# A change to a kernel

A Trainium2 kernel in raw Bass. Each change is traced through the code before it is run; then its result is given, and at the end why.

## The inputs

From the reference program:

~~~python
D_MODEL = 1024
BATCH = 1
SEQ = 256
DEPTH = 1
POOL_WINDOWS = (2, 4, 8, 16)
POOL_WIDTH = D_MODEL // 2
POOL_GROUP = POOL_WIDTH // len(POOL_WINDOWS)
HEAD_DIM = 64
N_HEADS = (D_MODEL // 2) // HEAD_DIM
N_KV_HEADS = 2
ATTN_WIDTH = N_HEADS * HEAD_DIM
KV_WIDTH = N_KV_HEADS * HEAD_DIM
WINDOW = 128
BLOCK = 128
ROPE_THETA = 500000.0
ROT_DIM = HEAD_DIM // 4
MIX_WIDTH = POOL_WIDTH + ATTN_WIDTH
IN_WIDTH = POOL_WIDTH + ATTN_WIDTH + 2 * KV_WIDTH
D_FF = 2816
EPS = 1e-6
NEG_INF = -1e30
CHUNK = 64
Q_BLOCK = 128
N_MEM = 256
SSD_HEADS = 16
SSD_HEAD_DIM = 64
SSD_D_INNER = SSD_HEADS * SSD_HEAD_DIM
SSD_GROUPS = 4
SSD_STATE = 128
SSD_CONV = 4
SSD_XBC = SSD_D_INNER + 2 * SSD_GROUPS * SSD_STATE
MLA_HEADS = 16
MLA_Q_RANK = 384
MLA_KV_RANK = 256
MLA_NOPE = 64
MLA_ROPE = 32
MLA_V = 64
ROPE_THETA_2 = 10000.0
MIX_WIDTH_2 = SSD_D_INNER + MLA_HEADS * MLA_V
IN_SSD = SSD_D_INNER + SSD_XBC + SSD_HEADS
IN_MLA = MLA_Q_RANK + MLA_KV_RANK + MLA_ROPE
MEM_HEADS = 4
def setup_inputs(seed=0):
    out = dict(first_inputs(seed))
    for name, value in second_inputs(seed + 1).items():
        if name != "x":
            out[name + "_2"] = value
    return out
def setup_inputs(seed=0):
    import zlib
    import numpy as np
    out = dict(_drawn_inputs(seed))
    spreads = {}
    factors = {'sinks': 5.391,
     'ffn2_post': 3.181,
     'norm_mix_w_2': 4.384,
     'ssd_conv_b_2': 8.0,
     'ssd_norm_w_2': 6.729,
     'mla_q_norm_w_2': 8.0,
     'mla_kv_norm_w_2': 8.0,
     'norm_memx_w_2': 8.0,
     'norm_mem_w_2': 8.0,
     'norm_ffn_w_2': 6.183,
     'ffn_conv_b_2': 26.319,
     'norm_final_w_2': 22.069,
     'ssd_d_2': 24.293}
    for name, (base, spread) in spreads.items():
        noise = np.random.default_rng([zlib.crc32(name.encode()), seed]).standard_normal(out[name].shape)
        drawn = base * np.exp(spread * noise) if base else spread * noise
        out[name] = __import__('jax').numpy.asarray(drawn.astype(out[name].dtype))
    for name, factor in factors.items():
        out[name] = (out[name] * factor).astype(out[name].dtype)
    return out
~~~

## The kernel

This version passes the check below. Parts that the changes do not touch are left out, as marked.

~~~python
from contextlib import ExitStack
import numpy as np
import concourse.bass as bass
from concourse import mybir
F32 = mybir.dt.float32
F32R = mybir.dt.float32r
BF16 = mybir.dt.bfloat16
I32 = mybir.dt.int32
ACT = mybir.ActivationFunctionType
ALU = mybir.AluOpType
AX = mybir.AxisListType
P = 128
TT = 2
# ... lines 14 to 25 left out
MH, NOPE, ROPE, MV = 16, 64, 32, 64
# ... lines 27 to 34 left out
NCH = DFF // FC
RING = 3
UW = 2048
# ... lines 38 to 44 left out
UNITS = _n
SPARE = {}
# ... lines 47 to 49 left out
HOME = {u: SPARE.get(u, (u - sum(v < u for v in SPARE)) % RING) for u in range(UNITS)}
HOME_BEFORE = {u: max((v for v in range(u) if HOME[v] == HOME[u]), default=None) for u in range(UNITS)}
# ... lines 52 to 54 left out
NIDX = {n: i for i, (n, _) in enumerate(NORMS)}
# ... lines 56 to 90 left out
def constants():
# ... lines 92 to 97 left out
    for g, w in enumerate(POOL_WINDOWS):
        m = ((t[:, None] <= t[None, :]) & (t[:, None] > t[None, :] - w)) / np.minimum(t + 1, w)[None, :]
        m = m - np.eye(S)
        at = C_BAND + g * 384
# ... lines 102 to 114 left out
def two_blocks(nc, a, consts, mla_rows, out):
    with ExitStack() as ctx:
        def sb(name, shape, dt=F32):
            return ctx.enter_context(nc.sbuf_tensor(name, shape, dt))
        def sem(name):
            return ctx.enter_context(nc.semaphore(name))
        raw = [sb(f"raw{i}", [P, UW]) for i in range(RING)]
        w_hi = [sb(f"w_hi{i}", [P, UW], F32R) for i in range(RING)]
        w_lo = [sb(f"w_lo{i}", [P, UW], F32R) for i in range(RING)]
# ... lines 124 to 127 left out
        hT_hi = sb("hT_hi", [P, 2, S], F32R)
        hT_lo = sb("hT_lo", [P, 2, S], F32R)
# ... lines 130 to 159 left out
        rec = sb("rec", [P, 2, TT, 4])
        conv_now = sb("conv_now", [P, 8, 2])
        k_rope = sb("k_rope", [P, TT, ROPE])
        sm = sb("sm", [P, 12, TT * SH])
        (mx3, neg3, sum3, rec3) = (sb(n, [P, MEMH * TT]) for n in ("mx3", "neg3", "sum3", "rec3"))
        with ExitStack() as under_arena:
            under_arena.enter_context(nc.sbuf_tensor("below_end_hT", [P, 4096], F32))
            end_hi = under_arena.enter_context(nc.sbuf_tensor("end_hi", [P, 2, S], F32R))
            end_lo = under_arena.enter_context(nc.sbuf_tensor("end_lo", [P, 2, S], F32R))
            under_arena.enter_context(nc.sbuf_tensor("below_spare", [P, 10592 - 4096 - 4 * S], F32))
            for i in range(2):
                w_hi.append(under_arena.enter_context(nc.sbuf_tensor(f"spare_hi{i}", [P, UW], F32R)))
                w_lo.append(under_arena.enter_context(nc.sbuf_tensor(f"spare_lo{i}", [P, UW], F32R)))
        arena = sb("arena", [P, 18784])
        def view(at, *dims):
            v = arena[:, at:at + int(np.prod(dims))]
            if len(dims) == 2:
                return v.rearrange("p (a b) -> p a b", a=dims[0])
            if len(dims) == 3:
                return v.rearrange("p (a b c) -> p a b c", a=dims[0], b=dims[1])
            return v
        rows = view(0, 4, P)
        act_in = view(0, TT, 512)
        u_s = view(0, 4, S)
        r_row = view(3072, S)
        diag = view(3328, TT, P)
        ones = view(3584, P)
        conv_y = view(1024, 4, S)
        silu_g = view(2048, 2, 256)
        act_s = view(2560, 2, 256)
        z1 = view(0, TT, 1280)
        qT1 = view(2560, 4, S)
        kT1 = view(3584, S)
        dT = view(3840, 4, S)
        pool_y = view(4864, TT, PW)
        o1 = view(5888, TT, PW)
        prob1 = [view(6912 + i * 512, 512) for i in range(2)]
        probT1 = [view(at, 512) for at in (7936, 9728)]
        w_pool_sb = view(8704, 4, P)
        pool_scale = view(9216, 512)
        zg = view(0, TT, D)
        tail = view(2048, TT, TAILW)
        xbcT = view(3424, 16, S)
        xbc_in = [view(7520 + i * 1024, TT, 512) for i in range(2)]
        xs_tok = view(7520, TT, D)
        conv_x = view(9568, 4, S)
        xdt = view(9568, TT, D)
        steps = view(11616, SH, P)
        decay = [view(13664 + i * 512, 4, P) for i in range(2)]
        cbm = view(14688, SG, 3 * P)
        y_ssd = view(16224, TT, D)
        qT2 = view(0, MH, S)
        rope_tmp = [view(7520 + 512 * i, TT, MH, ROT2 // 2) for i in range(4)]
        q_tok = view(4448, TT, MH, QK)
        o2T = view(7520, KT, S)
        k_tok = view(9568, TT, MH, QK)
        v_tok = view(12640, TT, MH * MV)
        kT2 = view(14688, MH, S)
        kT3 = view(4096, KT, S)
        v3 = view(6144, TT, D)
        qT3 = view(8192, KT, S)
        prob3 = [view(2048 + i * 512, 512) for i in range(2)]
        probT3 = [view(3072 + i * 512, 512) for i in range(2)]
        def prob(gi):
            return view(4448 + gi % 2 * 1536, 1536)
        def prob_T(gi):
            return view(9568 + gi % 2 * 1536, 1536)
        ps = ctx.enter_context(nc.psum_tensor("ps", [P, 8, 512], F32))
        dn = ps[:, 4:8, :].rearrange("p (t h) n -> p t (h n)", t=TT)
        y_banks = ps[:, 6:8, :].rearrange("p b n -> p (b n)")
        sums_of = lambda name: ssq_mla if name == "mla" else ssq
        factors_of = lambda name: rstd_mla if name == "mla" else rstd
        def banks(b, n):
            return ps[:, b:b + n, :].rearrange("p b n -> p (b n)")
        ident = cst[:, C_ID:C_ID + P]
        tri = cst[:, C_TRI:C_TRI + P]
        later = cst[:, C_GT:C_GT + P]
        ident_n = lambda n: cst[0:n, C_ID:C_ID + n]
        def bc(ap, n):
            return ap.unsqueeze(ap.ndim).broadcast_to(list(ap.shape) + [n])
        def bh(ap, n):
            return ap.unsqueeze(1).broadcast_to([ap.shape[0], n] + list(ap.shape[1:]))
        weights_in = [sem(f"weights_in{i}") for i in range(RING)]
        (rounded, resid, unit_used) = map(sem, ("rounded", "resid", "unit_used"))
        x_in = [sem(f"x_in{t}") for t in range(TT)]
        (small_in, pos_in, ident_in, rows_in, gain_in, mem_in, mask_rows_in, out_written) = map(sem, (
            "small_in", "pos_in", "ident_in", "rows_in", "gain_in", "mem_in", "mask_rows_in", "out_written"))
        (cols_ps, cols_ready, consts_bf, half_ready, exp_warm) = map(sem, (
            "cols_ps", "cols_ready", "consts_bf", "half_ready", "exp_warm"))
        (ang_ready, trig_ready) = map(sem, ("ang_ready", "trig_ready"))
        (ssq_done, rstd_done, scaled, xt_ps, xt_hi, xt_lo) = map(sem, (
            "ssq_done", "rstd_done", "scaled", "xt_ps", "xt_hi", "xt_lo"))
        (gu_ps, silu_done, s_ready, hT_ps, hT_hi_done, hT_lo_done) = map(sem, (
            "gu_ps", "silu_done", "s_ready", "hT_ps", "hT_hi_done", "hT_lo_done"))
        (end_hT_ps, end_hT_hi, end_hT_lo, half_done) = map(sem, (
            "end_hT_ps", "end_hT_hi", "end_hT_lo", "half_done"))
        first_in = sem("first_in")
        (first_rounded, first_resid) = map(sem, ("first_rounded", "first_resid"))
        (last_hi, last_lo, out_act, out_dve) = map(sem, (
            "last_hi", "last_lo", "out_act", "out_dve"))
        gain_done = sem("gain_done")
        (diag_ready, r_ps, r_ready, uT_ps, up_ready) = map(sem, (
            "diag_ready", "r_ps", "r_ready", "uT_ps", "up_ready"))
        (u_ready, taps_ready, tap2, tap1, tap0, conv_silu, conv_s) = map(sem, (
            "u_ready", "taps_ready", "tap2", "tap1", "tap0", "conv_silu", "conv_s"))
        (post_ssq_done, post_sum_done, post_rstd_done, post_t, x_half, x_ready) = map(sem, (
            "post_ssq_done", "post_sum_done", "post_rstd_done", "post_t", "x_half", "x_ready"))
        (z1_act, z1_dve, pool_half, dT_ps, dT_ready, pool_ps, pool_ready) = map(sem, (
            "z1_act", "z1_dve", "pool_half", "dT_ps", "dT_ready", "pool_ps", "pool_ready"))
        (rope1_done, qT1_ps, kT1_ps, qT1_ready, kT1_ready) = map(sem, (
            "rope1_done", "qT1_ps", "kT1_ps", "qT1_ready", "kT1_ready"))
        (sc1_ps, neg1_ready, p1_ready, arg1_ready, sexp1_ready, pT1_ps, pT1_act, pT1_dve, o1_ps, o1_ready) = map(sem, (
            "sc1_ps", "neg1_ready", "p1_ready", "arg1_ready", "sexp1_ready", "pT1_ps", "pT1_act", "pT1_dve", "o1_ps",
            "o1_ready"))
        (wa_factor0, wa_scaled0) = map(sem, ("wa_factor0", "wa_scaled0"))
        (sc_ps, negm_ready, p_ready, pT_ps, pT_ready, o_ps, o_ready) = map(sem, (
            "sc_ps", "negm_ready", "p_ready", "pT_ps", "pT_ready", "o_ps", "o_ready"))
        (in2_act, in2_dve, xbT_ps, conv_first, conv_tap, xbc_ready) = map(sem, (
            "in2_act", "in2_dve", "xbT_ps", "conv_first", "conv_tap", "xbc_ready"))
        (dt_arg, dt_exp, adt_ready, dt_ready, cum_ps, cum_exp, cb_ps, cbm_ready) = map(sem, (
            "dt_arg", "dt_exp", "adt_ready", "dt_ready", "cum_ps", "cum_exp", "cb_ps", "cbm_ready"))
        (off_read, side_added, y0_read, zs_ready, skip_added) = map(sem, (
            "off_read", "side_added", "y0_read", "zs_ready", "skip_added"))
        (xs_ps, xs_tok_ready, xdt_ready, skip_ready, xd_end_ready, steps_ready, dm_ps, dm_exp, dm_masked, y_ps,
         off_ps, y_ready) = map(sem, ("xs_ps", "xs_tok_ready", "xdt_ready", "skip_ready", "xd_end_ready",
                                      "steps_ready", "dm_ps", "dm_exp", "dm_masked", "y_ps", "off_ps", "y_ready"))
        (q2_act, q2_dve, kv_ps, kv_act, kv_dve, k_rope_done, k_rope_spread, rope2_done, mT_ps, mT_act,
         mT_dve) = map(sem, ("q2_act", "q2_dve", "kv_ps", "kv_act", "kv_dve", "k_rope_done",
                             "k_rope_spread", "rope2_done", "mT_ps", "mT_act", "mT_dve"))
        (m_act, m_dve, m3_act, m3_dve) = map(sem, ("m_act", "m_dve", "m3_act", "m3_dve"))
        (pT3_act, rec_ready, recT_ps, recT_ready, o2_hi, o2_lo) = map(sem, (
            "pT3_act", "rec_ready", "recT_ps", "recT_ready", "o2_hi", "o2_lo"))
        (q3_ready, p3_scaled, o3_hi, o3_lo) = map(sem, ("q3_ready", "p3_scaled", "o3_hi", "o3_lo"))
        (act_step, dve_step, pool_step) = map(sem, ("act_step", "dve_step", "pool_step"))
        def kt_of(name):
            parts = dict(NORMS)[name]
            return -(-sum(parts) // P) if parts else KT
        def kts(name, k=0):
            i = NIDX[name]
            return sum(kt_of(n) * (TT if n in BY_TILE else 1) for n, _ in NORMS[:i]) + k
        def turn_at(name, t, k):
            b = (4 + 2 * t, 2, 5 + 2 * t, 3)[k // 2]
            return ps[:, b, k % 2 * P:k % 2 * P + P]
        REAL = [n for n, p in NORMS if p]
        def parts_done(name):
            return sum(TT * len(dict(NORMS)[n]) for n in REAL[:REAL.index(name) + 1])
        END = {name: U0[name] + n for name, n in LAYERS}
        PART0 = {"wp": 1}
        COL0 = {"wp": 512}
        def pT1_is(engine, w):
            if w in PT_BY_ACT:
                engine.wait_ge(pT1_act, PT_BY_ACT.index(w) + 1)
            else:
                engine.wait_ge(pT1_dve, w - sum(v < w for v in PT_BY_ACT) + 1)
        def wa_at(t, k):
            return ps[:, 3 - t, k * P:k * P + P]
        def heads_of(w, v):
            t, heads = WINDOWS[w]
            return v[:, t * HEADS + heads[0]:t * HEADS + heads[-1] + 1]
        TURN_BANK = {n: 4 if n in ("f0", "win", "f1", "in2", "f2") else
                     2 if n == "mla" else 3 if n == "out_ssd" else 0 for n, _ in NORMS}
        MT_BANK = (0, 1, 2, 7)
        XU = ["f0", "wout", "f1", "out_ssd", "out_mla", "mo", "f2"]
        POST = ["f0", "wout", "f1", "final"]
        POST_SCALE = {"f0": 2.0, "wout": 1.0, "f1": 2.0, "final": 1.0}
        XS_OF = {"f0": 0, "win": 1, "f1": 2, "in2": 3, "mq": 5, "f2": 6}
        def hT_n(fc):
# ... lines 327 to 350 left out
        def _(sp):
            def load(k, dst_src, c=0):
                if not isinstance(c, int) or k + 3 * c >= RING:
                    sp.wait_ge(resid, 3 * c + (k - RING + 1))
                for i, (dst, src) in enumerate(dst_src):
                    first = isinstance(c, int) and k == 0 and i < 2
                    sp.dma_start(dst, src).then_inc(first_in if first else weights_in[k % RING], 16)
# ... lines 358 to 369 left out
            def down(k, w, c):
                src = w.rearrange("(c k p) n -> c k p n", k=2, p=P)
                dst = raw[k % RING][:, :].rearrange("p (k n) -> p k n", k=2)
                rows_ = w.rearrange("(c p) n -> p c n", p=P)
                return [(dst[:, j], rows_[:, bass.ds(2 * c + j, 1), :].rearrange("p c n -> p (c n)")) for j in range(2)]
            def feed_forward(name, gu, dw):
# ... lines 376 to 381 left out
                load(u + 4, down(u + 4, dw, 0))
                with sp.Fori(0, NCH - 2) as j:
                    load(u + 5, gate_up(u + 5, gu, 0, j + 2), j)
                    load(u + 6, gate_up(u + 6, gu, 1, j + 2), j)
                    load(u + 7, down(u + 7, dw, j + 1), j)
                k = u + 3 * NCH - 1
                load(k, down(k, dw, NCH - 1))
# ... lines 389 to 406 left out
            for n, c in enumerate(IN2_CHUNKS):
# ... lines 408 to 434 left out
            for t in range(TT):
                for h, done in enumerate((out_act, out_dve)):
                    c = slice(512 * h, 512 * h + 512)
# ... lines 438 to 441 left out
        def _(act):
# ... lines 443 to 449 left out
            def split(k, c=0):
# ... lines 451 to 456 left out
                act.activation(w_hi[HOME[k]][:, 0:n], raw[k % RING][:, 0:n], ACT.Copy).then_inc(rounded, 1)
            def split_first(k, part, n):
                c = slice(UW // n * part, UW // n * part + UW // n)
# ... lines 460 to 463 left out
                act.activation(w_hi[k][:, c], raw[k][:, c], ACT.Copy).then_inc(rounded if part == n - 1 else first_rounded, 1)
            def squares(name, tiles=range(TT)):
                parts = dict(NORMS)[name]
                if parts:
                    for i, src in enumerate(mem_parts[name]):
# ... lines 469 to 485 left out
            def turned(name, first, n):
                parts = dict(NORMS)[name]
                for k in range(first, first + n):
# ... lines 489 to 499 left out
            def turned_tile(name, t, first=0, n=KT):
                for k in range(first, first + n):
# ... lines 502 to 551 left out
            def chunk(f, conv, k, c, peeled):
# ... lines 553 to 593 left out
                elif conv:
# ... lines 595 to 610 left out
                    act.activation(hT_hi[:, :, :], act_s[:, :, :], ACT.Copy).then_inc(hT_hi_done, 1)
                elif peeled == NCH - 1:
                    for t in range(TT):
                        act.wait_ge(end_hT_ps, TT * f + t + 1)
                        act.activation(hT_half(hT_hi, t), hT_half(ps[:, 2, :].rearrange("p (q n) -> p q n", q=2), t),
# ... lines 616 to 618 left out
                else:
                    act.wait_ge(hT_ps, j + (hT_n(fc) + 1))
                    act.activation(hT_hi[:, :, :].rearrange("p a b -> p (a b)"), ps[:, 2, :],
# ... lines 622 to 680 left out
            def attention(first, n):
                for gi in range(first, first + n):
                    exps(gi)
                    split(U0["out_ssd"] + gi - first + 2)
# ... lines 685 to 699 left out
            def window_exps(w):
# ... lines 701 to 705 left out
                for i, h in enumerate(heads):
# ... lines 707 to 812 left out
            for t in range(TT):
                act.activation(xs_tok[:, t, :], dn[:, t, :], ACT.Copy).then_inc(xs_tok_ready, 1)
# ... lines 815 to 896 left out
            act.activation(v3[:, 0, :], dn[:, 0, :], ACT.Copy).then_inc(m_act, 1)
# ... lines 898 to 940 left out
        def _(pool):
# ... lines 942 to 981 left out
            for i, name in enumerate(["positions", "positions_2"]):
# ... lines 983 to 985 left out
            for i, name in enumerate(["ssd_dt_bias_2", "ssd_a_log_2", "ssd_d_2"]):
# ... lines 987 to 1058 left out
        def _(dve):
# ... lines 1060 to 1068 left out
            def split(k, c=0):
# ... lines 1070 to 1072 left out
                dve.wait_ge(rounded, 3 * c + (k + 1))
                TTn(w_lo[HOME[k]][:, 0:n], raw[k % RING][:, 0:n], w_hi[HOME[k]][:, 0:n].bitcast(F32),
                    ALU.subtract).then_inc(resid, 1)
            def split_first(k, part, n):
                c = slice(UW // n * part, UW // n * part + UW // n)
                if part == n - 1:
                    dve.wait_ge(rounded, k + 1)
                else:
                    dve.wait_ge(first_rounded, (0, 3, 4)[k] + part + 1)
                TTn(w_lo[k][:, c], raw[k][:, c], w_hi[k][:, c].bitcast(F32),
                    ALU.subtract).then_inc(resid if part == n - 1 else first_resid, 1)
            def rstd_is(name):
                dve.wait_ge(rstd_done, REAL.index(name) + 1)
            def scaled_input(name):
                parts = dict(NORMS)[name]
                if name in SCALE_FIRST:
                    rstd_is(name)
                    at = COL0.get(name, 0)
                    for i, src in enumerate(mem_parts[name]):
# ... lines 1092 to 1097 left out
            def turned(name, first, n):
                parts = dict(NORMS)[name]
                for k in range(first, first + n):
# ... lines 1101 to 1113 left out
            def turned_tile(name, t, first=0, n=KT):
                for k in range(first, first + n):
# ... lines 1116 to 1120 left out
            def times_gain(name, t):
                i = POST.index(name)
                for h in range(2):
# ... lines 1124 to 1128 left out
                    c = slice(512 * h, 512 * h + 512)
                    TTn(xs[:, t, c], ps[:, 4 + 2 * t + h, :], gain_row[:, c], ALU.mult).then_inc(post_t, 1)
            def into_x(name, t):
# ... lines 1132 to 1134 left out
                for h in range(2):
                    c = slice(512 * h, 512 * h + 512)
# ... lines 1137 to 1148 left out
            def add_to_x(name):
                dve.wait_ge(unit_used, END[name])
                for t in range(TT):
                    TTn(X[:, t, :], dn[:, t, :], X[:, t, :], ALU.add).then_inc(x_ready, 1)
            def add_half(name, t, h):
                half_is_done(dve, name, t, h)
                c = slice(512 * h, 512 * h + 512)
                TTn(X[:, t, c], dn[:, t, c], X[:, t, c], ALU.add).then_inc(x_ready if h else x_half, 1)
# ... lines 1157 to 1159 left out
            def chunk(f, conv, k, c, peeled):
# ... lines 1161 to 1195 left out
                if conv and peeled == NCH - 1:
                    def last_tap(tap, p):
                        back = 2 - tap
                        for i, q in enumerate((p, p + 2)):
# ... lines 1200 to 1221 left out
                elif conv:
# ... lines 1223 to 1234 left out
                    TTn(hT_lo[:, :, :], act_s[:, :, :], hT_hi[:, :, :].bitcast(F32), ALU.subtract).then_inc(hT_lo_done, 1)
                elif peeled == NCH - 1:
                    for t in range(TT):
                        dve.wait_ge(end_hT_hi, TT * f + t + 1)
                        TTn(hT_half(hT_lo, t), hT_half(ps[:, 2, :].rearrange("p (q n) -> p q n", q=2), t),
                            hT_half(hT_hi, t).bitcast(F32), ALU.subtract).then_inc(end_hT_lo, 1)
                    split(k + 5)
                else:
                    dve.wait_ge(hT_hi_done, j + (hT_n(fc) + 1))
                    TTn(hT_lo[:, :, :].rearrange("p a b -> p (a b)"), ps[:, 2, :],
                        hT_hi[:, :, :].rearrange("p a b -> p (a b)").bitcast(F32), ALU.subtract).then_inc(hT_lo_done, 1)
            n1 = ROT1 // 2
            def angles():
# ... lines 1248 to 1253 left out
                for half in range(2):
                    for b, (lo, n) in enumerate(((0, n1), (n1, ROT2 // 2))):
# ... lines 1256 to 1334 left out
            def attn_out_lo(gi):
                dve.wait_ge(o2_hi, gi + 1)
                dve.wait_ge(o_ready, gi + 1)
                pair = slice(2 * gi, 2 * gi + 2)
                TTn(xT_lo[:, pair, :], o2T[:, pair, :], xT_hi[:, pair, :].bitcast(F32), ALU.subtract).then_inc(o2_lo, 1)
            def side_add(i):
                dve.wait_ge(unit_used, U0["out_ssd"] + i + 1)
                c = slice(256 * i, 256 * i + 256)
# ... lines 1343 to 1379 left out
            def window_out(t):
                c = slice(t * HEADS, t * HEADS + HEADS)
# ... lines 1382 to 1448 left out
            def dt_and_x():
# ... lines 1450 to 1471 left out
                for t in range(TT):
                    dve.wait_ge(xs_tok_ready, t + 1)
                    TTn(xdt[:, t, :].rearrange("p (h n) -> p h n", h=SH), dn[:, t, :].rearrange("p (h n) -> p h n", h=SH),
                        bc(dtv[:, t, :], SP_), ALU.mult).then_inc(xdt_ready, 1)
            def masked_cb():
                for i, g in enumerate(CB_ORDER):
# ... lines 1478 to 1617 left out
            nc.vector.tensor_copy(v3[:, 1, :], dn[:, 1, :]).then_inc(m_dve, 1)
            def mem_max(h):
                dve.wait_ge(sc_ps, 2 * MG + h + 1)
                c = slice(h * TT, h * TT + TT)
# ... lines 1622 to 1628 left out
            def mem_scale(h):
                c = slice(h * TT, h * TT + TT)
# ... lines 1631 to 1670 left out
            def final_gain(t, h):
                c = slice(512 * h, 512 * h + 512)
# ... lines 1673 to 1695 left out
        def _(pe):
            def product(out_, lhs, rhs, first, last, **kw):
                (lh, ll), (rh, rl) = lhs, rhs
                pe.matmul(out_, lh, rh, start=first, stop=False, **kw)
# ... lines 1700 to 1703 left out
            def wt(k, at, n):
                return w_hi[HOME[k]][:, at:at + n], w_lo[HOME[k]][:, at:at + n]
            def norm(name, first=0, n=None):
                if name in SCALE_FIRST and first == 0:
                    pe.wait_ge(scaled, SCALE_FIRST.index(name) + 1)
                src = {"mla": tail[:, :, T_Q:T_Q + QR + KVR]}.get(name, xs if name in SCALE_FIRST else X)
                for t in range(TT):
# ... lines 1711 to 1715 left out
                    for k in range(first, first + (n or kt_of(name))):
# ... lines 1717 to 1737 left out
            def first_chunk(name, k, done0=None):
                for t in range(TT):
                    for half in range(2):
# ... lines 1741 to 1745 left out
                        for r in range(4):
# ... lines 1747 to 1752 left out
                            elif t == 0:
                                pe.wait_ge(resid, k + half + 1)
# ... lines 1755 to 1761 left out
            def rows_there(name, i):
                pe.wait_ge(resid, U0[name] + i + 1)
# ... lines 1764 to 1767 left out
                        pe.wait_ge(o2_lo, i + 1)
                    elif name == "wout":
                        xT_there("wp" if i >= 2 else "wa", 2 * (i % 2) + r + (0 if i >= 2 else 4))
                    else:
                        xT_there(name, 2 * i + r)
            def row_half(name, i, r, t, h):
                return product(dn[:, t, 512 * h:512 * h + 512], xT(2 * i + r, t), wt(U0[name] + i, 1024 * r + 512 * h, 512),
                               i == 0 and r == 0, i == 3 and r == 1)
            def by_rows(name, i, between=None):
                rows_there(name, i)
                for r in range(2):
                    if r and between is not None:
                        between()
                    for t in range(TT):
                        for h in range(2):
                            last = row_half(name, i, r, t, h)
                last.then_inc(unit_used, 1)
            def rows_by_tile(name):
                rows_there(name, 2)
                for t in range(TT):
                    for r in range(2):
                        for h in range(2):
                            last = row_half(name, 2, r, t, h)
                    if t:
                        last.then_inc(unit_used, 1)
                    else:
                        rows_there(name, 3)
                    for h in range(2):
                        for r in range(2):
                            last = row_half(name, 3, r, t, h)
                        last.then_inc(unit_used if t and h else half_done, 1)
            def turned_result(name):
                for i in range(4):
                    k = U0[name] + i
                    pe.wait_ge(resid, k + 1)
                    for ft in range(KT):
                        if i == 0 or ft == 0:
                            xT_there(name, max(2 * i + 1, ft // 2 * 2 + 1))
                        for r in range(2):
                            hi, lo = wt(k, 1024 * r + P * ft, P)
                            out_ = ps[:, ft // 2, ft % 2 * S:ft % 2 * S + S]
                            row_tile = 2 * i + r
                            last = product(out_, (hi, lo), (xT_hi[:, row_tile, :], xT_lo[:, row_tile, :]),
                                           row_tile == 0 and ft % 2 == 0, row_tile == KT - 1, skip_group_check=True)
                    last.then_inc(unit_used, 1)
            def chunk(k, b, n=512):
                for half in range(2):
                    pe.wait_ge(resid, k + half + 1)
                    for t in range(TT):
                        for r in range(4):
                            last = product(ps[:, b + t, 0:n], xT(4 * half + r, t), wt(k + half, n * r, n),
                                           half == 0 and r == 0, half == 1 and r == 3)
                    last.then_inc(unit_used, 1)
            def narrow(k, b, nk, at, n, stride, there=None):
                pe.wait_ge(resid, k + 1)
                for t in range(TT):
                    for r in range(nk):
                        if t == 0 and there is not None:
                            xT_there(there, r)
                        last = product(ps[:, (b + t) % 8, 0:n], xT(r, t), wt(k, stride * r + at, n), r == 0, r == nk - 1)
                return last
            def gate_up(k, j, between=None):
                for half in range(2):
                    pe.wait_ge(resid, 3 * j + (k + half + 1))
                    for t in range(TT):
                        if between is not None and half == 0 and t == 1:
                            between()
                        for r in range(4):
                            last = product(ps[:, t, :], xT(4 * half + r, t), wt(k + half, 512 * r, 512),
                                           half == 0 and r == 0, half == 1 and r == 3)
                        if half == 1 and t == 0:
                            last.then_inc(gu_ps, 1)
                    last.then_inc(unit_used, 1)
            def down_part(k, r, t, first):
                for h in range(2):
                    last = product(dn[:, t, 512 * h:512 * h + 512],
                                   (hT_hi[:, r, t * P:t * P + P], hT_lo[:, r, t * P:t * P + P]),
                                   wt(k, 1024 * r + 512 * h, 512), first and r == 0, False)
                return last
            def down_half(k, r, t, h, hi, lo):
                return product(dn[:, t, 512 * h:512 * h + 512],
                               (hi[:, r, t * P:t * P + P], lo[:, r, t * P:t * P + P]),
                               wt(k, 1024 * r + 512 * h, 512), False, r == 1)
            def down(k, j, n_hT, first):
# ... lines 1852 to 1860 stand in the diff
                    last = down_part(k, r, t, False)
                return last
            def end_turn(f, t):
                pe.wait_ge(s_ready, 2 * (f * NCH + NCH - 1) + t + 1)
                if t:
                    pe.wait_ge(end_hT_lo, TT * f + 1)
                for q in range(2):
                    last = pe.transpose(ps[:, 2, q * S + t * P:q * S + t * P + P], act_s[:, t, q * P:q * P + P], ident)
                last.then_inc(end_hT_ps, 1)
            def factor_row():
                pe.wait_ge(diag_ready, 3)
                pe.matmul(ps[:, 6, 0:S], ones, diag[:, :, :].rearrange("p a b -> p (a b)"), start=True,
                          stop=True).then_inc(r_ps, 1)
            def conv_up(k, j, c):
                for half in range(2):
                    pe.wait_ge(resid, 3 * j + (k + half + 1))
                    for n in range(16):
                        r, q = (n // 4, n % 4) if half == 0 else (n % 4, (0, 2, 1, 3)[n // 4])
                        if half == 0 and n < 2 and c > 1:
                            pe.wait_ge(u_ready, 2 * j + (2 * c - 3 + n))
                        last = product(ps[:, q % 2, q // 2 * S:q // 2 * S + S], wt(k + half, 512 * r + P * q, P),
                                       (xT_hi[:, 4 * half + r, :], xT_lo[:, 4 * half + r, :]),
                                       half == 0 and r == 0 and q < 2, half == 1 and r == 3, skip_group_check=True)
                        if half == 1 and n == 7:
                            last.then_inc(gu_ps, 1)
                    last.then_inc(unit_used, 1)
            def turn(f, conv, j, c):
                if conv:
                    for t in range(TT):
                        pe.wait_ge(up_ready, t + 1)
                        for q in range(4):
                            last = pe.transpose(ps[:, 2 + q // 2, q % 2 * S + t * P:q % 2 * S + t * P + P],
                                                act_in[:, t, q * P:q * P + P], ident)
                    last.then_inc(uT_ps, 1)
                else:
                    for t in range(TT):
                        pe.wait_ge(s_ready, 2 * j + (2 * (f * NCH + c) + t + 1))
                        for q in range(2):
                            last = pe.transpose(ps[:, 2, q * S + t * P:q * S + t * P + P],
                                                act_s[:, t, q * P:q * P + P], ident)
                    last.then_inc(hT_ps, 1)
            def small_columns():
                pe.wait_ge(rows_in, 16 * (len(ROWS) + 3))
                for i, n in enumerate(ROW_TILES):
                    last = pe.transpose(ps[:, 3, COL_AT[i]:COL_AT[i] + n], rows[0:n, i, :], ident_n(n))
                last.then_inc(cols_ps, 1)
            def feed_forward(f, conv):
                name = f"f{f}"
                u = U0[name]
                n_hT = hT_n(f * NCH)
                first_chunk(name, u, gu_ps)
                if conv:
                    factor_row()
                    turn(f, conv, 0, 0)
                    conv_up(u + 2, 0, 1)
                    pe.wait_ge(r_ready, 1)
                else:
                    pe.wait_ge(s_ready, 2 * f * NCH + 1)
                    gate_up(u + 2, 0, lambda: turn(f, conv, 0, 0))
                down(u + 4, 0, n_hT + 1, True)
                if not conv:
                    turn(f, conv, 0, 1)
                with pe.Fori(0, NCH - 3) as j:
                    if conv:
                        conv_up(u + 5, j, 2)
                    else:
                        gate_up(u + 5, j)
                    down(u + 7, j, n_hT + 2, False)
                    if not conv:
                        turn(f, conv, j, 2)
                if f == 0:
                    small_columns()
                if conv:
                    conv_up(u + 3 * NCH - 4, 0, NCH - 1)
                else:
                    gate_up(u + 3 * NCH - 4, 0)
                k9, k10 = u + 3 * NCH - 2, u + 3 * NCH - 1
                if conv:
                    down(k9, 0, n_hT + NCH - 1, False)
                    pe.wait_ge(last_lo, 1)
                else:
                    pe.wait_ge(hT_lo_done, n_hT + NCH - 1)
                    down_tile(k9, 0)
                    end_turn(f, 0)
                    last = down_tile(k9, 1)
                    last.then_inc(unit_used, 1)
                    end_turn(f, 1)
                for t in range(TT):
                    if not conv:
                        pe.wait_ge(end_hT_lo, TT * f + t + 1)
                    pe.wait_ge(resid, k10 + 1)
                    for n in range(4):
                        h, r = (n % 2, n // 2) if conv and t == 0 else (n // 2, n % 2)
                        if conv and t == 0 and n == 2:
                            pe.wait_ge(last_lo, 2)
                        last = down_half(k10, r, t, h, *((end_hi, end_lo) if conv else (hT_hi, hT_lo)))
                        if r == 1:
                            last.then_inc(unit_used if t and h else half_done, 1)
            def scores(gi):
                kind, g, nk, hg, dv = GROUPS[gi]
                if gi and GROUPS[gi - 1][0] == kind:
                    pe.wait_ge(p_ready, 2 * gi)
                at = 0
                for t in range(TT):
                    if gi == 0:
                        pe.wait_ge(mT_act, 7 + t)
                        pe.wait_ge(mT_dve, 5 + 2 * t)
                    n = nk[t] * P
                    keys = slice(0, n)
                    for h in range(hg):
                        head = hg * g + h
                        out_ = banks(0, 3)[:, at + h * n:at + h * n + n]
                        last = pe.matmul(out_, qT2[0:QK + 2, head, t * P:t * P + P], kT2[0:QK + 2, head, keys],
                                         start=True, stop=True)
                    last.then_inc(sc_ps, 1)
                    at += hg * n
            def turn_probs(gi):
                kind, g, nk, hg, dv = GROUPS[gi]
                pe.wait_ge(p_ready, 2 * gi + 2)
                if gi:
                    pe.wait_ge(pT_ready, gi)
                for h in range(hg):
                    for i, block in enumerate((h, hg + 2 * h, hg + 2 * h + 1)):
                        at = (3 * h + i) * P
                        last = pe.transpose(banks(3, 3)[:, at:at + P], prob(gi)[:, block * P:block * P + P], ident)
                last.then_inc(pT_ps, 1)
            def turn_factors(gi):
                pe.wait_ge(rec_ready, gi + 1)
                if gi:
                    pe.wait_ge(o_ready, gi)
                for pair in range(2):
                    for t in range(TT):
                        at = pair * S + t * P
                        last = pe.transpose(ps[:, 6, at:at + P], o2T[:, 2 * gi + t, pair * P:pair * P + P], ident)
                last.then_inc(recT_ps, 1)
            def weighted(gi):
                kind, g, nk, hg, dv = GROUPS[gi]
                pe.wait_ge(pT_ready, gi + 1)
                if gi == 3:
                    pe.wait_ge(pT3_act, 1)
                pe.wait_ge(recT_ready, gi + 1)
                for pair in range(2):
                    for kt in range(TT):
                        for h in range(2 * pair, 2 * pair + 2):
                            v = v_tok[:, kt, (4 * g + h) * MV:(4 * g + h + 1) * MV]
                            rows_ = slice(h % 2 * MV, h % 2 * MV + MV)
                            last = pe.matmul(ps[rows_, 6, pair * S + kt * P:pair * S + S], v,
                                             prob_T(gi)[:, 3 * h * P + kt * S:3 * h * P + S + kt * P],
                                             start=(kt == 0), stop=(kt == 1), skip_group_check=True)
                last.then_inc(o_ps, 1)
            def out_ssd(i, t, between=None):
                k = U0["out_ssd"] + i
                if t == 0:
                    pe.wait_ge(resid, k + 1)
                    if i:
                        pe.wait_ge(side_added, i)
                for r in range(KT):
                    if i == 0 and t == 0:
                        xT_there("out_ssd", r)
                    if r == 4 and between is not None:
                        between()
                    last = product(ps[:, 7, t * 256:t * 256 + 256], xT(r, t), wt(k, 256 * r, 256), r == 0, r == KT - 1)
# ... lines 2023 to 2028 left out
            def pool_part(half, t, rs):
                if half == 1 and t == 0 or half == 0:
                    pe.wait_ge(resid, u + 4 + half)
# ... lines 2032 to 2035 left out
            def window_scores(w):
# ... lines 2037 to 2043 left out
                for i in range(len(heads)):
                    for v in (w, w + 1):
                        h = WINDOWS[v][1][i]
                        at = h // 4 * HD
                        last = pe.matmul(ps[:, v % 2, i * n:i * n + n], qT1[at:at + HD, h % 4, t * P:t * P + P],
                                         kT1[at:at + HD, 0:n], start=False, stop=True, skip_group_check=True)
# ... lines 2050 to 2058 left out
            def window_weighted(w):
                pT1_is(pe, w)
                t, heads = WINDOWS[w]
                for i, h in enumerate(heads):
# ... lines 2063 to 2075 left out
            def wout_first(t, r):
                k = U0["wout"]
                if t == 0 and r == 0:
                    pe.wait_ge(resid, k + 1)
                pe.wait_ge(xt_lo, kts("wa", 4 * t + r + 1))
                for h in range(2):
                    last = product(dn[:, t, 512 * h:512 * h + 512], xT(r, t), wt(k, 1024 * r + 512 * h, 512), r == 0, False)
# ... lines 2083 to 2121 left out
            for g in range(4):
# ... lines 2123 to 2125 left out
                last = pe.matmul(out_[:, P:S], z1[:, 1, g * P:g * P + P], cst[:, at + S:at + S + P], start=False, stop=True,
                                 skip_group_check=True)
# ... lines 2128 to 2166 left out
            def z_part(n, half, t, rs):
                k = in2_unit0(n) + half
                pe.wait_ge(resid, k + 1)
# ... lines 2170 to 2181 left out
            for t in range(TT):
                for ft in range(8):
                    last = pe.transpose(dn[:, t, ft * P:ft * P + P], xbcT[:, ft, t * P:t * P + P], ident)
# ... lines 2185 to 2189 left out
            for g in CB_ORDER:
                if g == 0:
                    pe.wait_ge(in2_act, 7)
                for i, (s_, l_) in enumerate(((0, 0), (1, 1), (0, 1))):
# ... lines 2194 to 2252 left out
            for s_ in range(4):
                k = U0["kvup"] + s_ // 2
                pe.wait_ge(resid, k + 1)
# ... lines 2256 to 2301 left out
            pe.wait_ge(resid, k + 1)
            pe.wait_ge(o2_lo, 1)
            for t in range(TT):
# ... lines 2305 to 2307 left out
                for r in range(2):
                    for h in range(2):
                        last = product(dn[:, t, 512 * h:512 * h + 512], xT(r, t), wt(k, 1024 * r + 512 * h, 512),
# ... lines 2311 to 2324 left out
            def mem_q(h, between=None):
# ... lines 2326 to 2328 left out
                pe.wait_ge(resid, k + 1)
                for r in range(KT):
# ... lines 2331 to 2334 left out
                    for j in range(2):
                        last = product(ps[:, MEM_Q_BANK[h], j * S:j * S + S], wt(k, 256 * r + P * j, P),
                                       (xT_hi[:, r, :], xT_lo[:, r, :]), r == 0 and j == 0, r == KT - 1,
                                       skip_group_check=True)
# ... lines 2339 to 2394 left out
def kernel(**inputs):
# ... lines 2396 to 2404 left out
    for name, v in zip(("shape_constants", "mla_mask_rows"), constants()):
        arrays[name] = v
        fixed.append(nc.dram_tensor(name, v.shape, F32, kind="ExternalInput").ap())
# ... lines 2408 to 2411 left out
~~~

## The check

Each version is built for the chip and then run in the instruction-level simulator with its race detector on. The run must end, and the outputs must be finite and agree with the reference within bounds. A version can fail by a data race, a semaphore race, a deadlock, NaN or inf, wrong values, a read of memory that it has not written, or a refusal by the build. The simulator fills memory that was never written with NaN and refuses most reads of bytes that still belong to an earlier tile. The race detector takes semaphore waits and drains, with what follows from them, as order. Queue order serves between TensorE's matmuls and transposes, except in the row-tile case below; on another engine it does not order a compute instruction's write after an earlier compute instruction's read, whatever the distance. It also counts as data races, when nothing orders them, two engines on one PSUM bank and 32-partition quadrant, reads included; two matmuls from different row tiles of one tiling mode into one bank and quadrant; and two Pool instructions in which different Q7 cores both read or both write the same 16 partitions, the cores being counted from each operand's start partition. A wait on an engine's compute instruction covers its earlier compute instructions. Most reads of SBUF or PSUM bytes last written under another tensor's name are refused, padding included.

## Change 1, to the kernel above

~~~diff
--- before.py
+++ after.py
@@ -1852,9 +1852,17 @@
                 pe.wait_ge(hT_lo_done, j + n_hT)
                 pe.wait_ge(resid, 3 * j + (k + 1))
                 for r in range(2):
-                    for t in range(TT):
-                        last = down_part(k, r, t, first)
+                    last = down_rows(k, r, first and r == 0)
                 last.then_inc(unit_used, 1)
+            def down_rows(k, r, first):
+                order = [(0, 0, 0), (0, 1, 1), (1, 0, 0), (1, 1, 1), (0, 1, 0), (0, 0, 1), (1, 1, 0), (1, 0, 1)]
+                for n, (lhs, rhs) in enumerate(((hT_hi, w_hi), (hT_hi, w_lo), (hT_lo, w_hi))):
+                    for m, (t, h, half) in enumerate(order):
+                        rows_ = slice(64 * half, 64 * half + 64)
+                        last = pe.matmul(dn[:, t, 512 * h:512 * h + 512], lhs[rows_, r, t * P:t * P + P],
+                                         rhs[HOME[k]][rows_, 1024 * r + 512 * h:1024 * r + 512 * h + 512],
+                                         start=(first and n == 0 and m < 4), stop=False, skip_group_check=True)
+                return last
             def down_tile(k, t):
                 pe.wait_ge(resid, k + 1)
                 for r in range(2):
~~~

### Trace

1. The diff has two hunks, both in the PE block.
   - In `down`, the loop over `t` calling `down_part(k, r, t, first)` becomes one call `down_rows(k, r, first and r == 0)` per `r`. The waits on `hT_lo_done` and `resid` and the `unit_used` increment stay.
   - The new `down_rows` reads `hT_hi`, `hT_lo`, `w_hi[HOME[k]]` and `w_lo[HOME[k]]` in partition halves 0:64 and 64:128, and writes `dn[:, t, 512*h:...]`. `start` is set for n = 0, m < 4 of the first call, and `stop=False` throughout.

2. Banks. `dn = ps[:, 4:8, :].rearrange("p (t h) n -> p t (h n)", t=TT)`, so `dn[:, t, 512h:512h+512]` is bank 4 + 2t + h, one full 2 KiB bank. Every output has 128 partitions, so each matmul covers all four quadrants of its bank.

3. Operands. The stationary is `lhs[rows_, r, t*P:t*P+P]`, 64 partitions by 128 columns. The moving operand is 64 by 512. Both start at partition 0 or 64, and both are F32R. Weight columns `1024*r + 512*h` up to +512 match the `wt(k, 1024 * r + 512 * h, 512)` of `down_part`, and end at 2048 = `UW` for r = 1, h = 1. The operands are legal and in bounds.

4. Are all contributions present? Per n, `order` holds eight triples. Each (t, h) appears once with half 0 and once with half 1: (0,0) at m = 0 and 5, (0,1) at m = 1 and 4, (1,0) at m = 2 and 7, (1,1) at m = 3 and 6. The two halves together make the 128-deep contraction. The three pairs are hi·hi, hi·lo and lo·hi. The rest of `product` is left out, so its exact terms are not compared.

5. Do the start flags lose a partial sum? For `first` and r = 0, n = 0, the matmuls at m = 0, 1, 2, 3 write banks 4, 5, 6, 7 with `start`, one per bank. From m = 4 on, everything accumulates. For r = 1 the argument is False, and for later chunks `first` is False. In program order, no bank is cleared twice, so the arithmetic is right.

6. Are the inputs there? `pe.wait_ge(hT_lo_done, j + n_hT)` covers `hT_lo`, and the subtraction making it waits for `hT_hi_done`, which covers `hT_hi`. `pe.wait_ge(resid, 3 * j + (k + 1))` covers `w_lo`, whose producer waited on `rounded` for `w_hi`. The names match `wt`. No input is read early.

7. Which row tile does each matmul use? With 64 contraction partitions, half 0 occupies array rows 0 to 63 and half 1 rows 64 to 127. The sequence of (bank, row tile) for one n is: (4, low), (5, high), (6, low), (7, high), (5, low), (4, high), (7, low), (6, high). Neighbours always have different banks. The question is whether the repeats are ordered.

8. Bank 5 is written by the high tile at m = 1 and by the low tile at m = 4. Bank 4 is written by the low tile at m = 0 and the high tile at m = 5. At the turn to the next n, bank 6 high (m = 7) is followed by bank 6 low (m = 2). Between these, `down_rows` contains only matmuls: no wait, no drain, no semaphore increment. The sole increment is after both r passes.

9. Does queue order close it? The Trainium skill's PSUM page states that different row tiles cannot access one PSUM bank at the same time, that the ISA does not restrict this, and that software must synchronise them. The check likewise excepts row tiles from queue order on TensorE. The tensor-engine page says matmuls start and complete in program order, but it also has different row tiles run concurrently, a few ns apart, so three intervening matmuls supply no synchronisation. `order` only spaces the conflicting pairs, which leaves them unordered.

10. How often is it met? The first call is `down(u + 4, 0, n_hT + 1, True)` of the first feed-forward, with `first` true. Its pair m = 1, m = 4 on bank 5 already conflicts in all four quadrants. The loop trips `down(u + 7, j, ...)` and the conv path's `down(k9, ...)` repeat it. `down_tile` still uses `down_part` with 128 partitions, so it has one row tile.

11. Completion: `last.then_inc(unit_used, 1)` follows the last matmul as before, and the count stays one per `down`. No deadlock or semaphore change follows.

12. Ranking: values, bounds and semaphores come out consistent. The certain fault is the unordered pair of row tiles accumulating into one PSUM bank and quadrant, first at bank 5 in the first `down`. The forecast is a data race report.

Verdict before the run: it fails with a data race (chance of passing: 8 in 100).

### Result

The version failed with a data race.

~~~text
PsumBankConflict: PSUM bank conflict (core 0): PE WRITE(ps) and the earlier PE WRITE(ps) both use PSUM bank 5, partitions 0-31, and nothing orders them: the earlier instruction is PE instruction #124 and engine PE is only synchronized with PE instructions through #86. PSUM collision: two Tensor Engine matmuls from different row tiles (stationary operands at SBUF partitions 64 and 0, tiling mode 64x128) write the same PSUM bank quadrant (partitions 0-127 and 0-127) without ordering. The PE array runs different row tiles of one tiling mode concurrently; on trn2 this is NRT error 1004 (PSUM_COLLISION) at 4 or more fp32 columns per matmul and silently wrong sums at 1-2 columns.
Prior Instruction I-3059 :  PE Matmult out=[dt.float32@ps_set+2560:[[4096, 128], [1, 512]]] in=[dt.float32r@w_hi1_set+131584:[[2048, 64], [1, 512]], dt.float32r@hT_hi_set+32768:[[512, 64], [1, 128]]] start_tensor_calc=True stop_tensor_calc=False tile_size=(64, 128) tile_position=(64, 0) 
Current Instruction I-3062 :  PE Matmult out=[dt.float32@ps_set+2560:[[4096, 128], [1, 512]]] in=[dt.float32r@w_hi1_set+512:[[2048, 64], [1, 512]], dt.float32r@hT_hi_set:[[512, 64], [1, 128]]] start_tensor_calc=False stop_tensor_calc=False tile_size=(64, 128) tile_position=(0, 0) 
~~~

## Trying a fix

Steps 8 to 10 found it. I-3059 is m = 1, tile (64, 0); I-3062 is m = 4, tile (0, 0); both write bank 5 at `ps` offset 2560, with no wait between. Every repeat needs order: one tile per bank per pass, and a completion wait before the halves swap.

~~~diff
--- before.py
+++ after.py
@@ -259,4 +259,5 @@
             "last_hi", "last_lo", "out_act", "out_dve"))
         gain_done = sem("gain_done")
+        rows_done = sem("rows_done")
         (diag_ready, r_ps, r_ready, uT_ps, up_ready) = map(sem, (
             "diag_ready", "r_ps", "r_ready", "uT_ps", "up_ready"))
@@ -1852,15 +1853,20 @@
                 pe.wait_ge(hT_lo_done, j + n_hT)
                 pe.wait_ge(resid, 3 * j + (k + 1))
-                for r in range(2):
-                    last = down_rows(k, r, first and r == 0)
+                for swap in range(2):
+                    if swap:
+                        pe.wait_ge(rows_done, j + n_hT)
+                    for r in range(2):
+                        last = down_rows(k, r, swap, first and swap == 0 and r == 0)
+                    if not swap:
+                        last.then_inc(rows_done, 1)
                 last.then_inc(unit_used, 1)
-            def down_rows(k, r, first):
-                order = [(0, 0, 0), (0, 1, 1), (1, 0, 0), (1, 1, 1), (0, 1, 0), (0, 0, 1), (1, 1, 0), (1, 0, 1)]
+            def down_rows(k, r, swap, first):
+                order = [(0, 0, swap), (0, 1, 1 - swap), (1, 0, swap), (1, 1, 1 - swap)]
                 for n, (lhs, rhs) in enumerate(((hT_hi, w_hi), (hT_hi, w_lo), (hT_lo, w_hi))):
-                    for m, (t, h, half) in enumerate(order):
+                    for t, h, half in order:
                         rows_ = slice(64 * half, 64 * half + 64)
                         last = pe.matmul(dn[:, t, 512 * h:512 * h + 512], lhs[rows_, r, t * P:t * P + P],
                                          rhs[HOME[k]][rows_, 1024 * r + 512 * h:1024 * r + 512 * h + 512],
-                                         start=(first and n == 0 and m < 4), stop=False, skip_group_check=True)
+                                         start=(first and n == 0), stop=False)
                 return last
             def down_tile(k, t):
@@ -1949,5 +1955,5 @@
                 else:
                     pe.wait_ge(hT_lo_done, n_hT + NCH - 1)
-                    down_tile(k9, 0)
+                    down_tile(k9, 0).then_inc(rows_done, 1)
                     end_turn(f, 0)
                     last = down_tile(k9, 1)
~~~

Each bank keeps one row tile per pass, and `rows_done` orders the swap. The next `down` is likely ordered by the reuse of `hT_hi`, which must wait for this one's reads. The count follows `hT_lo_done`: one per `down`, and one at `down_tile(k9, 0)`, where no `down` runs. The main risk is `hT_n`, left out; a different base would deadlock. Dropping the group-check exemption restores the default used by `down_part`, since each bank holds one plain group. Chance of passing: 85 in 100.

The patched version passed the check.

The run confirms that the patch cures the fault. Not every different base of the count would deadlock, as the text before the run says: one too high in the wait would, while one too low would let the wait pass early and leave the race. The base of the count and the order between one `down` and the next rest on left-out lines; the pass agrees with both. Dropping `skip_group_check=True` was not tested alone, and the patched version was not run on a chip.

## Why change 1 failed

The deciding rule is in the Trainium skill's PSUM page: different row tiles may not access one bank at the same time, and software must order them. The check's exception to TensorE queue order says the same. Before the change `down_part` used all 128 partitions, one row tile, so queue order served.

A chip would likely be harmed: that page measured error 1004 for such writes at 4 or more fp32 columns, and these have 512. This exact spacing is not run on a chip.

The trace in hindsight. The forecast was right, and by the real cause. Step 9 decided it: queue order does not serve across row tiles. Steps 7 and 8 had already set out the pair that the message names.

Step 9 has one false count: "three intervening matmuls". Between m = 1 and m = 4 stand two, m = 2 and m = 3. The other gaps in the order are two or four, and none is three. The conclusion does not depend on it. Step 1 miscounts too: the diff has one hunk, which holds both the change in `down` and the new `down_rows`; nothing rests on that.

The result settles the question of whether spacing or program order shields the pair: the checker takes neither. Step 4 left the exact terms of `product` uncompared, since most of its body is left out. The failure does not test that; the patched version uses the same three pairs of terms and passed with its values within bounds.

To carry over. When matmuls from different row tiles of one tiling mode write one PSUM bank, as when a contraction is split into partition halves, list bank, quadrant and row tile per instruction. Between two different row tiles on the same bank and quadrant, look for a semaphore wait or a drain, or a chain of waits through other engines, that orders the later after the earlier; matmuls in between do not order them.
